# A change to a kernel

A Trainium2 kernel in raw Bass. Each change is traced through the code before it is run; then its result is given, and at the end why.

## The inputs

From the reference program:

~~~python
D_MODEL = 1024
BATCH = 1
SEQ = 128
DEPTH = 1
DEC_BATCH = 1
DEC_SEQ = 1024
PAST_LEN = 128
GRID_W = 64
D_MIX = D_MODEL
HEAD_DIM = 64
ATTN_WIDTH = D_MIX // 2
HYENA_WIDTH = D_MIX - ATTN_WIDTH
N_HEADS = ATTN_WIDTH // HEAD_DIM
N_KV_HEADS = 2
GQA_GROUP = N_HEADS // N_KV_HEADS
HY_GROUP_DIM = 64
HY_GROUPS = HYENA_WIDTH // HY_GROUP_DIM
ROPE_THETA = 10000.0
ROPE_FREQS = HEAD_DIM // 4
Q_BLOCK = 128
HY_ORDER = 2
HY_SHORT = 3
HY_DIRS = 2
HY_BANDS = 16
HY_POS_DIM = 1 + 2 * HY_BANDS
HY_FILTER_HIDDEN = 64
HY_DECAY_MIN = 3.0
HY_DECAY_MAX = 15.0
N_GROUPS = 4
EXPERTS_PER_GROUP = 8
N_EXPERTS = N_GROUPS * EXPERTS_PER_GROUP
TOP_K_INNER = 2
EXPERT_FF = D_MODEL // 4
Q_DIM = N_HEADS * HEAD_DIM
KV_DIM = N_KV_HEADS * HEAD_DIM
IN_WIDTH = Q_DIM + 2 * KV_DIM + (HY_ORDER + 1) * HYENA_WIDTH
DEEPNORM_ALPHA = (2.0 * DEPTH) ** 0.25
DEEPNORM_BETA = (8.0 * DEPTH) ** -0.25
EPS = 1e-6
kernel_name = 'hybrid_gqa_hyena_hmoe_diffusion_step'
~~~

The reference program's inputs, by name, type and shape:

~~~text
x_prompt: float32 [1, 128, 1024]
x_sample: float32 [1, 1024, 1024]
c: float32 [1, 1024]
cache_k: float32 [1, 1, 128, 2, 64]
cache_v: float32 [1, 1, 128, 2, 64]
c_ctx: float32 [1024]
w_mod: float32 [1, 1024, 6144]
b_mod: float32 [1, 6144]
w_in: float32 [1, 1024, 2304]
q_gain: float32 [1, 64]
k_gain: float32 [1, 64]
attn_out_gain: float32 [1, 512]
hy_short_w: float32 [1, 3, 1536]
hy_short_b: float32 [1, 1536]
hy_f_w1: float32 [1, 33, 64]
hy_f_b1: float32 [1, 64]
hy_f_w2: float32 [1, 64, 64]
hy_f_b2: float32 [1, 64]
hy_f_w3: float32 [1, 64, 2048]
hy_freq: float32 [1, 64]
hy_decay: float32 [1, 2048]
hy_skip: float32 [1, 2, 512]
hy_out_gain: float32 [1, 512]
w_out: float32 [1, 1024, 1024]
ln1_g: float32 [1, 1024]
ln1_b: float32 [1, 1024]
router_grp_w: float32 [1, 1024, 4]
router_grp_b: float32 [1, 4]
router_exp_w: float32 [1, 1024, 32]
router_exp_b: float32 [1, 32]
exp_w_gate: float32 [1, 32, 1024, 256]
exp_w_up: float32 [1, 32, 1024, 256]
exp_w_down: float32 [1, 32, 256, 1024]
ln2_g: float32 [1, 1024]
ln2_b: float32 [1, 1024]
~~~

## The kernel

This version passes the check below. Parts that the changes do not touch are left out, as marked.

~~~python
from contextlib import ExitStack
import concourse.bass as bass
import numpy as np
from concourse import mybir
ALU = mybir.AluOpType
ACT = mybir.ActivationFunctionType
AX = mybir.AxisListType
F32 = mybir.dt.float32
F32R = mybir.dt.float32r
I32 = mybir.dt.int32
P = 128
D = 1024
KT = D // P
LAT = 1024
CTX = 128
NLAT = LAT // P
NTILE = NLAT + 1
T = LAT + CTX
HEADS, KV, HD = 8, 2, 64
GQA = HEADS // KV
QKVW = (HEADS + 2 * KV) * HD
HW = 512
IN_W = QKVW + 3 * HW
CHUNK = 256
MOD_CHUNKS = 6 * D // CHUNK
COND_CHUNKS = 2 * D // CHUNK
QKV_CHUNKS = QKVW // CHUNK
HY_CHUNKS = 3 * HW // CHUNK
HALF = HW // 2
PASSES = 4
MODS_AFTER = (3, 3, 3, 3, 2, 2)
FEATS = 3 * HW // P
POS = 33
HID = 64
NEXP, EPG, NGRP = 32, 8, 4
FF = 256
ROUTE_W = NGRP + NEXP
MAX_BLOCKS = 50
ALPHA = 2.0 ** 0.25
EPS = 1e-6
NCLS = 9
CCLS = 2
C1, C2, C3 = (float(np.cos(np.pi * m / 8)) for m in (1, 2, 3))
ROUND_MAGIC = 12582912.0
TWO_PI_HI = 6.28125
TWO_PI_LO = float(2 * np.pi - 6.28125)
PI_BELOW = 3.1415925
RSQRT_SEED = float(0x5F3759DF)
BIG = 1e30
WAY_MATS = 3 * NCLS + 2 * CCLS
N_MATS = 2 * WAY_MATS
# ... lines 52 to 65 left out
def position_features():
    cols = []
    for length in (LAT, CTX):
        t = np.arange(length, dtype=np.float64) / length
        ang = 2.0 * np.pi * t[None, :] * np.arange(1, 17)[:, None]
        cols.append(np.concatenate([t[None, :], np.sin(ang), np.cos(ang)], 0))
    return np.ascontiguousarray(np.concatenate(cols, 1).astype(np.float32))
def negative_times():
    t = np.arange(P, dtype=np.float64)[:, None]
    lat = -(t + P * np.arange(NLAT)[None, :]) / LAT
    return np.ascontiguousarray(np.concatenate([lat, -t / CTX], 1).astype(np.float32))
def rotary_tables():
    t = np.arange(LAT)
    inv = 10000.0 ** (-np.arange(16) / 16.0)
    ang = np.stack([(t // 64)[:, None] * inv, (t % 64)[:, None] * inv], 1)
    cos = np.stack([np.cos(ang)] * 2, 2).reshape(LAT, HD)
    sin = np.stack([-np.sin(ang), np.sin(ang)], 2).reshape(LAT, HD)
    both = np.stack([cos, sin], 1).reshape(NLAT, P, 2, HD).transpose(1, 0, 2, 3)
    return np.ascontiguousarray(both.astype(np.float32))
def small_tables():
    eye, one = np.eye(P), np.ones((P, P))
    upper = np.triu(np.ones((P, P)), 1)
    row = np.broadcast_to(np.arange(P), (P, P))
    tok = np.arange(P)[:, None] + P * np.arange(32)[None, :]
    return np.ascontiguousarray(np.concatenate([eye, one, upper, row, tok], 1).astype(np.float32))
class Columns:
    count = 0
    def __init__(self, nc, start, end, dt=F32):
        self.nc, self.at, self.end, self.dt = nc, start, end, dt
    def take(self, width, pattern=None, rows=P, **sizes):
        assert self.at + width <= self.end, (self.at, width, self.end)
        Columns.count += 1
        with ExitStack() as place:
            if self.at:
                place.enter_context(self.nc.sbuf_tensor(f"before{Columns.count}", [P, self.at], F32))
            tensor = place.enter_context(self.nc.sbuf_tensor(f"buffer{Columns.count}", [P, width], self.dt))
        self.at += -(-width // 16) * 16
        ap = tensor[0:rows, :]
        return ap.rearrange(pattern, **sizes) if pattern else ap
def build(nc, I, O):
    ctx = ExitStack()
    with ctx:
        SB_COLS = 53000
        PS = ctx.enter_context(nc.psum_tensor("PS", [P, 8 * 512], F32))
        def bank(b, width=512, rows=P, at=0):
            return PS[0:rows, 512 * b + at:512 * b + at + width]
        def dram(name, shape, dt=F32):
            return nc.dram_tensor(name, shape, dt, kind="Internal").ap()
        mod_d = dram("mod_rows", [2, 6 * D])
        spec_d = dram("filter_spectra", [2, NCLS + CCLS, 2, P, HW])
        h2_d = dram("moe_inputs", [T, D])
        slot_y_d = dram("slot_outputs", [MAX_BLOCKS * P, D])
        sems = {}
        def sem(name):
            if name not in sems:
                sems[name] = ctx.enter_context(nc.semaphore(name))
            return sems[name]
        keep = Columns(nc, 0, 4096)
        tables = keep.take(4 * P + 32)
        ident, ones, upper, row128 = (tables[:, P * i:P * (i + 1)] for i in range(4))
        token_no = tables[:, 4 * P:4 * P + 32]
        ntime = keep.take(NTILE)
        N_COLS = 36 + 12 + 8 + 8 + 16 + 16
        cols = keep.take(N_COLS)
        taps = cols[:, 0:36].rearrange("p (f w) -> p f w", w=3)
        tap_bias = cols[:, 36:48]
        skip_col = cols[:, 48:56].rearrange("p (o c) -> p o c", o=2)
        out_gain = cols[:, 56:64]
        bmod_col = cols[:, 64:80].rearrange("p (s k) -> p s k", s=2)
        cond = cols[:, 80:96].rearrange("p (c k) -> p c k", c=2)
        cond_silu = keep.take(16, "p (k c) -> p k c", c=2)
        mod_col = keep.take(32, "p (c s k) -> p c s k", c=2, s=2)
        qk_gain = keep.take(640)
        route_bias = keep.take(ROUTE_W)
        hid_cols = keep.take(P)
        w1_sb = keep.take(HID)
        col_v = keep.take(8)
        col_q = keep.take(8)
        col_t = keep.take(8)
        col_r = keep.take(16, "p (o i) -> p o i", o=2)
        col_s = keep.take(8)
        tap_s = keep.take(12 * 8, "p (f l w) -> p f l w", l=2, w=4)
        bias_ring = keep.take(CHUNK)
        mod_ring = keep.take(2 * CHUNK, "p (r n) -> p r n", r=2)
        decay_0 = keep.take(HW)
        stat = keep.take(3 * 144, "p (a n) -> p a n", a=3)
        logits = keep.take(NTILE * ROUTE_W, "p (t e) -> p t e", t=NTILE)
        slot_token = keep.take(MAX_BLOCKS).bitcast(I32)
        control = keep.take(64, rows=1).bitcast(I32)
        slot_of = keep.take(2 * NTILE).bitcast(I32)
        mix_w = keep.take(2 * NTILE, "p (c t) -> p c t", c=2)
        bn = keep.take(48)
        token_col = keep.take(2).bitcast(I32)
        MATS0, WR0, TOP0 = 4096, 12032, 27392
        mats = Columns(nc, MATS0, WR0).take(N_MATS * P, "p (m q) -> p m q", q=P)
        U0 = TOP0 + NTILE * QKVW
        low = Columns(nc, MATS0 + WAY_MATS * P, WR0)
        h2T = low.take(T)
        win = low.take(4 * HALF, "p (r c) -> p r c", r=4)
        sq = low.take(2 * HALF, "p (r c) -> p r c", r=2)
        sq_sum = low.take(2 * HALF, "p (l c) -> p l c", l=2)
        spec_out = low.take(3 * HALF, "p (r c) -> p r c", r=3)
        low = Columns(nc, WR0, TOP0)
        wring = low.take(2 * KT * CHUNK, "p (r k n) -> p r k n", r=2, k=KT)
        xT = low.take(KT * T, "p (k t) -> p k t", k=KT)
        w3 = low.take(4 * HW)
        top = Columns(nc, U0, SB_COLS)
        hbuf = top.take(2 * NTILE * HALF, "p (j d c) -> p j d c", j=NTILE, d=2)
        AF_f = top.take(16 * HW, "p (i c) -> p i c", i=16)
        TT_f = top.take(10 * HW, "p (i c) -> p i c", i=10)
        decay = [decay_0, top.take(HW)]
        feats = AF_f[0:POS, 0:3, :].rearrange("p i c -> p (i c)")[:, 0:T]
        h1T = AF_f[0:HID, 3:6, :].rearrange("p i c -> p (i c)")[:, 0:T]
        arg = AF_f[0:HID, 6:9, :].rearrange("p i c -> p (i c)")[:, 0:T]
        turns = AF_f[0:HID, 9:12, :].rearrange("p i c -> p (i c)")[:, 0:T]
        top = Columns(nc, TOP0, SB_COLS)
        qkv = top.take(NTILE * QKVW, "p (t n) -> p t n", t=NTILE)
        U = [top.take(NTILE * HW, "p (t n) -> p t n", t=NTILE) for _ in range(3)]
        TAIL0 = top.at
        uc = top.take(2 * T, "p (r t) -> p r t", r=2)
        rope = Columns(nc, 50560, SB_COLS)
        rot = rope.take(NLAT * 2 * HD, "p (t s d) -> p t s d", t=NLAT, s=2)
        qk_work = rope.take(640)
        swap = rope.take(640)
        low = Columns(nc, WR0, TOP0)
        AF_h = low.take(16 * HW, "p (i c) -> p i c", i=16)
        TT_h = low.take(10 * HW, "p (i c) -> p i c", i=10)
        prod = low.take(4 * HW, "p (i c) -> p i c", i=4)
        tail = Columns(nc, TAIL0, SB_COLS)
        gbuf = tail.take(4 * HW, "p (r i c) -> p r i c", r=2, i=2)
        wbuf = tail.take(4 * HW, "p (r i c) -> p r i c", r=2, i=2)
        low = Columns(nc, MATS0, TOP0, F32R)
        qT = low.take(HEADS * T, "p (h t) -> p h t", h=HEADS)
        kT = low.take(4 * 10 * P, "p (s v t) -> p s v t", s=2, v=KV)
        q_split = low.take(2 * 2 * HEADS * HD, "p (r h s d) -> p r h s d", r=2, h=HEADS, s=2)
        k_split = low.take(2 * 2 * KV * 2 * HD, "p (r s v c d) -> p r s v c d", r=2, s=2, v=KV, c=2)
        low = Columns(nc, low.at, TOP0)
        probs = low.take(2 * NTILE * P, "p (r n) -> p r n", r=2)
        probsT = low.take(2 * NTILE * P, "p (r t n) -> p r t n", r=2, t=NTILE)
        mix_sq = low.take(2 * HW, "p (s c) -> p s c", s=2)
        tail = Columns(nc, TAIL0, SB_COLS)
        attn = tail.take(NTILE * HW, "p (t n) -> p t n", t=NTILE)
        gates = Columns(nc, U0 + NTILE * HW, TAIL0)
# ... lines 209 to 271 left out
        YG, YN = 4, 3
        fin = Columns(nc, U0, TAIL0)
        yg = fin.take(YG * 2 * D, "p (r c n) -> p r c n", r=YG, c=2)
        acc = fin.take(YN * D, "p (r n) -> p r n", r=YN)
        ynorm = Columns(nc, TOP0, TOP0 + YN * D).take(YN * D, "p (r n) -> p r n", r=YN)
        rs = {"spec": [sem(f"spectrum_stored{r}") for r in range(3)]}
        N_ITEMS = 2 * NTILE
        CLS_ORDER = (0, 8, 4, 2, 6, 1, 3, 5, 7)
        PART_OF = {0: 1, 8: 1, 4: 1, 2: 2, 6: 2}
        SPEC_ITEMS = [(part, cls) for cls in (*range(NCLS, NCLS + CCLS), *CLS_ORDER) for part in range(2)]
        SPEC_EARLY, SPEC_MID, N_SPEC = 2 * (CCLS + 3), 2 * (CCLS + 5), len(SPEC_ITEMS)
        SPEC_STORED = [16 * len(range(r, PASSES * N_SPEC, 3)) for r in range(3)]
        def w3_taps(o, half, d):
            at = 2 * HW * d + HW * o + HALF * half
            return w3[:, at:at + HALF]
        def taps_bank(n):
            return bank(2 + n % 2, HALF)
        def spec_bank(m):
            return bank(m % 2, HALF)
        def qkv_bank(m):
            return bank(6 + m % 2, CHUNK)
        def mod_bank(c):
            return bank(6 + c % 2, CHUNK, rows=2) if c < COND_CHUNKS else bank(MOD_PLACE[c], CHUNK, rows=2)
        def mat(cls, kind):
            way, kind = divmod(kind, 3)
            if cls < NCLS:
                return mats[:, WAY_MATS * way + 3 * cls + kind, :]
            return mats[:, WAY_MATS * way + 3 * NCLS + 2 * (cls - NCLS) + kind // 2, :]
        QKV_AT = COND_CHUNKS
        HY_AT = [QKV_AT + QKV_CHUNKS + c + sum(MODS_AFTER[:c]) for c in range(HY_CHUNKS)]
        MOD_AT = [*range(COND_CHUNKS), *(HY_AT[c] + 1 + i for c in range(HY_CHUNKS) for i in range(MODS_AFTER[c]))]
        MOD_PLACE = {COND_CHUNKS + sum(MODS_AFTER[:c]) + i: i for c in range(HY_CHUNKS) for i in range(MODS_AFTER[c])}
        def ring(at):
            return wring[:, at % 2, :, :]
        def ring_count(at):
            return 16 * (at // 2 + 1)
        ATT = [(h, t) for t in range(NTILE) for h in range(HEADS)]
        SQUARE_AT = {8 * t + 9: t for t in range(NLAT)}
        NORM_AT = {8 * t + 10: t for t in range(NLAT)}
        block = ctx.enter_context(nc.Block())
        @block.sync
        def _(sp):
            def load(dst, src, s, **kw):
                return sp.dma_start(dst, src, **kw).then_inc(sem(s), 16)
            def load_decay(o):
                for d in range(2):
                    load(decay[d], I["hy_decay"][2 * HW * d + HW * o:2 * HW * d + HW * (o + 1)].partition_broadcast(P), "decay_loaded")
            w_mod = I["w_mod"].rearrange("(p k) n -> p k n", k=KT)
            w_in = I["w_in"].rearrange("(p k) n -> p k n", k=KT)
            def load_w_mod(c):
                at = MOD_AT[c]
                load(ring(at), w_mod[:, :, CHUNK * c:CHUNK * (c + 1)], f"w_loaded{at % 2}")
            def load_w_in(c, at):
                load(ring(at), w_in[:, :, CHUNK * c:CHUNK * (c + 1)], f"w_loaded{at % 2}")
# ... lines 326 to 336 left out
            for c in range(2, COND_CHUNKS):
                sp.wait_ge(sem("mod_product"), c - 1)
                load_w_mod(c)
            load(mats[:, 0:WAY_MATS, :], I["mats"][:, 0:WAY_MATS, :], "mats_loaded")
            for c in range(2):
                sp.wait_ge(sem("mod_product"), COND_CHUNKS - 1 + c)
                load_w_in(c, QKV_AT + c)
            for r in range(2):
                sp.wait_ge(sem(f"cond_stored{r}"), 16 * (COND_CHUNKS // 2))
            for c in range(2):
                for s in range(2):
# ... lines 348 to 354 left out
            load_decay(1)
            def mods_before(c):
                return COND_CHUNKS + sum(MODS_AFTER[:c])
            sp.wait_ge(sem("qkv_product"), 2 * NTILE)
            load_w_in(QKV_CHUNKS, HY_AT[0])
            sp.wait_ge(sem("tiles_transformed"), 3 * PASSES)
            load(rot, I["rot"], "rot_loaded")
            for c in range(HY_CHUNKS):
                for i in range(MODS_AFTER[c]):
                    m = mods_before(c) + i
                    if i >= 2:
                        sp.wait_ge(sem("mod_product"), m - 1)
                    elif i == 1:
                        sp.wait_ge(sem("feature_product"), 2 * (c + 1))
                    elif c:
                        sp.wait_ge(sem("mod_product"), m)
                    else:
                        sp.wait_ge(sem("qkv_product"), QKV_CHUNKS * NTILE)
                    load_w_mod(m)
                if c + 1 < HY_CHUNKS:
                    sp.wait_ge(sem("mod_product"), mods_before(c + 1) - 1)
                    load_w_in(QKV_CHUNKS + c + 1, HY_AT[c + 1])
            for r in range(3):
                sp.wait_ge(rs["spec"][r], SPEC_STORED[r])
            load(mats[:, WAY_MATS:, :], I["mats"][:, WAY_MATS:, :], "mats_loaded")
            for r in range(2):
                sp.wait_ge(sem(f"mod_stored{r}"), 16 * ((MOD_CHUNKS - COND_CHUNKS) // 2))
            sp.wait_ge(sem("tokens_product"), 3 * FEATS)
            for q in range(2 * (NCLS + CCLS)):
                if q >= 2:
# ... lines 385 to 398 left out
            def load_mod(dst, c, s, name):
                load(dst, mod_d[c, D * s:D * (s + 1)].partition_broadcast(P), name)
# ... lines 401 to 445 left out
        def _(pool):
            scales = 0
            pool.memset(h2T[HID:P, :], 0.0).then_inc(sem("pads_zero"), 1)
            pool.memset(w3[HID:P, :], 0.0).then_inc(sem("pads_zero"), 1)
            pool.wait_ge(sem("pads_zero"), 2)
            added = 0
# ... lines 452 to 461 left out
            for c in range(COND_CHUNKS, MOD_CHUNKS):
                at = CHUNK * c
                pool.dma_start(bias_ring[0:2, :], I["b_mod"][at:at + CHUNK].partition_broadcast(2)).then_inc(sem("bias_loaded"), 16)
                pool.wait_ge(sem("bias_loaded"), 16 * (c - COND_CHUNKS + 1))
                pool.wait_ge(sem("mod_copied"), c + 1)
                piece = mod_ring[0:2, c % 2, :]
                pool.tensor_tensor(piece, piece, bias_ring[0:2, :], ALU.add).then_inc(sem("mod_biased"), 1)
                pool.wait_ge(sem("mod_biased"), c - COND_CHUNKS + 1)
                if 4 * D <= at < 5 * D:
                    scales += 1
                    pool.tensor_scalar(piece, piece, 1.0, None, ALU.add).then_inc(sem("scale_raised"), 1)
                    pool.wait_ge(sem("scale_raised"), scales)
                pool.dma_start(mod_d[:, at:at + CHUNK], piece).then_inc(sem(f"mod_stored{c % 2}"), 16)
            pool.wait_ge(sem("hyena_done"), 1)
            pool.memset(zeros, 0.0).then_inc(sem("zeros_ready"), 1)
# ... lines 477 to 509 left out
            def gather_outputs(t):
                if t >= YG:
                    pool.wait_ge(sem("acc_ready"), t - YG + 1)
                for c in range(2):
                    at = NTILE * c + t
                    pool.indirect_dma_start(
                        out=yg[:, t % YG, c, :], out_offset=None, in_=slot_y_d[:, :],
                        in_offset=bass.IndirectOffsetOnAxis(ap=slot_of[:, at:at + 1], axis=0),
                    ).then_inc(sem(f"yg_loaded{t % YG}"), 16)
# ... lines 519 to 531 left out
        def _(act):
            steps = [0]
            def own(ins):
                steps[0] += 1
                ins.then_inc(sem("act_step"), 1)
                act.wait_ge(sem("act_step"), steps[0])
            def copy_mod(c):
                act.wait_ge(sem("mod_product"), c + 1)
                if c >= COND_CHUNKS + 2:
                    act.wait_ge(sem(f"mod_stored{c % 2}"), 16 * ((c - COND_CHUNKS) // 2))
                elif c >= 2:
                    act.wait_ge(sem(f"cond_stored{c % 2}"), 16 * (c // 2))
                act.copy(mod_ring[0:2, c % 2, :], mod_bank(c)).then_inc(sem("mod_copied"), 1)
                if c < COND_CHUNKS:
                    act.wait_ge(sem("mod_copied"), c + 1)
                    act.dma_start(mod_d[:, CHUNK * c:CHUNK * (c + 1)], mod_ring[0:2, c % 2, :]).then_inc(
                        sem(f"cond_stored{c % 2}"), 16)
            def hidden(layer):
                act.wait_ge(sem("arg_ready"), layer + 1)
                dst = h1T if layer == 0 else h2T[0:HID, :]
                act.activation(dst, arg, ACT.Sin).then_inc(sem("sine_ready"), 1)
            def decays(o):
                act.wait_ge(sem("decay_loaded"), 32 * (o + 1))
                for d in range(2):
                    own(act.activation(decay[d], decay[d], ACT.Abs))
            def window(p, i):
                n, (j, d), half = N_ITEMS * p + i, divmod(i, 2), p % 2
                if n >= 4:
                    act.wait_ge(sem("taps_ready"), n - 3)
                act.activation(win[:, n % 4, :], decay[d][:, HALF * half:HALF * (half + 1)], ACT.Exp,
                               scale=ntime[:, j:j + 1]).then_inc(sem("window_ready"), 1)
            def square(p, i):
# ... lines 564 to 575 left out
            def copy_spectrum(p, i):
                o, half = divmod(p, 2)
                m, (part, cls) = N_SPEC * p + i, SPEC_ITEMS[i]
                act.wait_ge(sem("spectrum_product"), m + 1)
                if m >= 3:
                    act.wait_ge(rs["spec"][m % 3], 16 * (m // 3))
                act.copy(spec_out[:, m % 3, :], spec_bank(m)).then_inc(sem("spectrum_copied"), 1)
                act.wait_ge(sem("spectrum_copied"), m + 1)
                act.dma_start(spec_d[o, cls, part, :, HALF * half:HALF * (half + 1)], spec_out[:, m % 3, :]).then_inc(
                    rs["spec"][m % 3], 16)
            def copy_qkv(m):
                c, t = divmod(m, NTILE)
                act.wait_ge(sem("qkv_product"), m + 1)
                act.copy(qkv[:, t, CHUNK * c:CHUNK * (c + 1)], qkv_bank(m)).then_inc(sem("qkv_copied"), 1)
            act.wait_ge(sem("small_loaded"), 16 * 4)
            act.activation(cond_silu[:, :, :], cond.rearrange("p c k -> p k c"), ACT.Silu).then_inc(sem("cond_ready"), 1)
            hidden(0)
            for c in range(4):
# ... lines 594 to 629 left out
                for i in range(2):
                    window(p + 1, i)
                for i in range(N_ITEMS):
                    if i + 2 < N_ITEMS:
                        window(p + 1, i + 2)
                    square(p + 1, i)
                    if i % 2 == 1 and SPEC_MID + i // 2 < N_SPEC:
                        copy_spectrum(p, SPEC_MID + i // 2)
            def copy_mods(c):
                for i in range(MODS_AFTER[c]):
                    copy_mod(COND_CHUNKS + sum(MODS_AFTER[:c]) + i)
            def square_qk(t):
                if t:
                    act.wait_ge(sem("qk_ready"), t)
                act.activation(qk_work, qkv[:, t, 0:640], ACT.Square).then_inc(sem("qk_squared"), 1)
            act.wait_ge(sem("qkv_copied"), QKV_CHUNKS * NTILE)
            act.wait_ge(sem("tiles_transformed"), 3 * PASSES)
            square_qk(0)
            for f in range(FEATS):
                if 1 <= f < NTILE:
                    square_qk(f)
                for i, tiles in enumerate(((0, 4), (4, 8), (8, 9))):
                    g = 3 * f + i
                    n = tiles[1] - tiles[0]
                    act.wait_ge(sem("tokens_product"), g + 1)
                    act.copy(U[f // 4][:, tiles[0]:tiles[1], P * (f % 4):P * (f % 4 + 1)],
                             bank(6 + g % 2, P * n).rearrange("p (t c) -> p t c", t=n)).then_inc(sem("tokens_copied"), 1)
                if f % 2 == 0:
# ... lines 658 to 676 left out
            def exponent(i):
                h, t = ATT[i]
                n = NTILE * P if t < NLAT else P
                act.wait_ge(sem("max_ready"), i + 1)
                if i >= 2:
                    act.wait_ge(sem("probs_transposed"), i - 1)
                act.activation(probs[:, i % 2, 0:n], PS[:, 0:n], ACT.Exp, bias=nmax[:, i:i + 1], scale=1.0,
                               accum_out=psums[:, i:i + 1]).then_inc(sem("exp_ready"), 1)
            def square_mixers(t):
                act.wait_ge(sem("attn_out"), HEADS * (t + 1))
                if t:
                    act.wait_ge(sem("mix_normed"), t)
                act.activation(mix_sq[:, 0, :], attn[:, t, :], ACT.Square).then_inc(sem("mix_squared"), 1)
                act.activation(mix_sq[:, 1, :], U[0][:, t, :], ACT.Square).then_inc(sem("mix_squared"), 1)
            exponent(0)
            for i in range(len(ATT)):
# ... lines 693 to 697 left out
                if i >= 2:
                    act.wait_ge(sem("attn_product"), i - 1)
                act.copy(probsT[:, i % 2, 0:n, :], bank(3, P * n).rearrange("p (t n) -> p t n", t=n)).then_inc(sem("probsT_a"), 1)
                if i in SQUARE_AT:
                    square_mixers(SQUARE_AT[i])
            square_mixers(NLAT)
            def gain_half(t):
                act.wait_ge(sem("mix_transposed"), t + 1)
                if t >= 2:
                    act.wait_ge(sem("mix_product"), t - 1)
                for k in range(4):
                    ins = act.activation(mixT[:, t % 2, k, :], bank(0, P, at=P * k), ACT.Copy, scale=out_gain[:, k:k + 1])
                ins.then_inc(sem("mixT_a"), 1)
            gain_half(0)
            for step in range(NTILE + 2):
# ... lines 713 to 718 left out
                if t >= 1:
                    act.wait_ge(sem("logit_product"), t)
                act.copy(h2Tt[:, :, :], PS[:, 1024:2048].rearrange("p (k n) -> p k n", k=KT)).then_inc(sem("h2T_ready"), 1)
            act.wait_ge(sem("group_shifted"), 1)
            act.activation(r_exp[:, :, :], r_g[:, :, :], ACT.Exp).then_inc(sem("group_exp"), 1)
# ... lines 724 to 734 left out
            with act.Fori(0, pairs) as i:
# ... lines 736 to 739 left out
                for u in range(2):
                    act.wait_ge(sem("block_done"), 2 * i + u + 3)
                    act.wait_ge(sem(f"slot_y_stored{u}"), 16 * i + 16)
                    act.copy(ybuf[:, u, 0:512], bank((6, 2)[u])).then_inc(sem("y_a"), 1)
                    act.wait_ge(sem("y_a"), 2 * i + u + 3)
                    act.wait_ge(sem("y_d"), 2 * i + u + 3)
                    act.dma_start(slot_y_d[bass.ds(256 * i + P * u, P), :], ybuf[:, u, :]).then_inc(sem(f"slot_y_stored{u}"), 16)
            def normalise(t):
                act.wait_ge(sem("stats_ready"), t + 1)
                if t >= YN:
                    act.wait_ge(sem(f"y_stored{t % YN}"), 16 * (t // YN))
                at = 16 * (t % YN)
                act.activation(ynorm[:, t % YN, :], acc[:, t % YN, :], ACT.Identity, bias=bn[:, at + 15:at + 16],
                               scale=bn[:, at + 14:at + 15]).then_inc(sem("ynorm_ready"), 1)
# ... lines 754 to 763 left out
        def _(pe):
            def mm(out, lhsT, rhs, start=True, stop=True):
                return nc.tensor.matmul(out, lhsT, rhs, start=start, stop=stop)
            def turn(out, in_):
                return nc.tensor.transpose(out, in_, ident)
            def hidden(layer):
                w = w1_sb[0:POS, :] if layer == 0 else hid_cols[0:HID, 0:HID]
                x = feats if layer == 0 else h1T
                if layer:
                    pe.wait_ge(sem("sine_ready"), 1)
                for c in range(3):
                    n = min(512, T - 512 * c)
                    last = mm(bank(c, n, rows=HID), w, x[:, 512 * c:512 * c + n])
                last.then_inc(sem("hidden_product"), 1)
            def modulation(c):
                at = MOD_AT[c]
                pe.wait_ge(sem(f"w_loaded{at % 2}"), ring_count(at))
                if c >= 2:
                    pe.wait_ge(sem("mod_copied"), c - 1)
                for k in range(KT):
                    last = mm(mod_bank(c), cond_silu[:, k, :], ring(at)[:, k, :], k == 0, k == KT - 1)
                last.then_inc(sem("mod_product"), 1)
            def taps(p, i):
                n, (j, d), (o, half) = N_ITEMS * p + i, divmod(i, 2), divmod(p, 2)
                if n >= 2:
                    pe.wait_ge(sem("taps_ready"), n - 1)
                mm(taps_bank(n), h2T[:, P * j:P * (j + 1)], w3_taps(o, half, d)).then_inc(sem("taps_product"), 1)
            def norms(p):
                pe.wait_ge(sem("sq_added"), 16 * (p + 1))
                if p:
                    pe.wait_ge(sem("norms_taken"), p)
                for lc in range(2):
                    for b in range(2):
                        last = mm(bank(4 + b, 1, at=lc), sq_sum[:, lc, P * b:P * (b + 1)], ones[:, 0:1])
                last.then_inc(sem("norm_product"), 1)
            def skip_rows(p):
                pe.wait_ge(sem("skip_scaled"), p + 1)
                for lc in range(2):
                    for b in range(2):
                        last = mm(bank(4 + lc, P, rows=1, at=HALF + P * b), col_s[:, 2 * b + lc:2 * b + lc + 1], ident)
                last.then_inc(sem("skip_row"), 1)
            def spectrum(p, i):
                m, (part, cls) = N_SPEC * p + i, SPEC_ITEMS[i]
                pe.wait_ge(sem("tiles_transformed"), 3 * p + (PART_OF.get(cls, 3) if cls < NCLS else 1))
                if m >= 2:
                    pe.wait_ge(sem("spectrum_copied"), m - 1)
                out, c = spec_bank(m), slice(HALF * part, HALF * (part + 1))
                if cls >= NCLS:
                    last = mm(out, mat(cls, 2 * part), hbuf[:, NLAT, part, :])
                elif cls in (0, 8):
                    last = mm(out, mat(cls, 2 * part), AF_f[:, cls, c])
                elif part == 0:
                    mm(out, mat(cls, 0), AF_f[:, cls, c], True, False)
                    last = mm(out, mat(cls, 1), AF_f[:, 8 + cls, c], False, True)
                else:
                    mm(out, mat(cls, 2), AF_f[:, cls, c], True, False)
                    last = mm(out, mat(cls, 0), AF_f[:, 8 + cls, c], False, True)
                last.then_inc(sem("spectrum_product"), 1)
            def project_qkv(m):
                c, t = divmod(m, NTILE)
                at = QKV_AT + c
                pe.wait_ge(sem(f"w_loaded{at % 2}"), ring_count(at))
                if m >= 2:
                    pe.wait_ge(sem("qkv_copied"), m - 1)
                for k in range(KT):
                    last = mm(qkv_bank(m), xT[:, k, P * t:P * (t + 1)], ring(at)[:, k, :], k == 0, k == KT - 1)
                last.then_inc(sem("qkv_product"), 1)
# ... lines 831 to 844 left out
            skip_rows(0)
            pe.wait_ge(sem("mod_copied"), COND_CHUNKS)
            pe.wait_ge(sem("hT_ready"), 2 * KT)
            pe.wait_ge(sem("mats_loaded"), 16)
# ... lines 849 to 865 left out
                    for i in range(SPEC_MID, N_SPEC):
                        spectrum(p, i)
                    continue
                for i in range(N_ITEMS):
                    taps(p + 1, i)
                    if i % 2 == 1 and SPEC_MID + i // 2 < N_SPEC:
                        spectrum(p, SPEC_MID + i // 2)
            pe.wait_ge(sem("spectrum_copied"), PASSES * N_SPEC)
            pe.wait_ge(sem("qkv_copied"), QKV_CHUNKS * NTILE)
            def to_tokens(f):
                pe.wait_ge(sem("conv_ready"), f + 1)
                for i, tiles in enumerate((range(0, 4), range(4, 8), range(8, 9))):
                    g = 3 * f + i
                    if g >= 2:
                        pe.wait_ge(sem("tokens_copied"), g - 1)
                    for a, t in enumerate(tiles):
                        last = turn(bank(6 + g % 2, P, at=P * a), uc[:, f % 2, P * t:P * (t + 1)])
                    last.then_inc(sem("tokens_product"), 1)
            for f in range(FEATS):
                at = HY_AT[f // 2]
                b = 3 * (f % 2)
                pe.wait_ge(sem(f"w_loaded{at % 2}"), ring_count(at))
                if f >= 2:
                    pe.wait_ge(sem("conv_ready"), f - 1)
                    pe.wait_ge(sem("mod_copied"), COND_CHUNKS + sum(MODS_AFTER[:f // 2]))
                for part, (t0, t1) in enumerate(((0, 512), (512, 1024), (1024, T))):
                    for k in range(KT):
                        last = mm(bank(b + part, t1 - t0), ring(at)[:, k, P * (f % 2):P * (f % 2 + 1)], xT[:, k, t0:t1],
                                  k == 0, k == KT - 1)
                last.then_inc(sem("feature_product"), 1)
                if f:
                    to_tokens(f - 1)
                if f % 2 == 1:
                    pe.wait_ge(sem("conv_ready"), f)
                    first = COND_CHUNKS + sum(MODS_AFTER[:f // 2])
                    for c in range(first, first + MODS_AFTER[f // 2]):
                        modulation(c)
            to_tokens(FEATS - 1)
            pe.wait_ge(sem("mod_copied"), MOD_CHUNKS)
            pe.wait_ge(sem("mats_loaded"), 32)
            def forward(o, idx):
                q = 11 * o + idx
                b = 2 * (q % 2)
                k = CLS_ORDER[idx] if idx < NCLS else idx
                pe.wait_ge(sem("z_transformed"), 3 * o + (PART_OF.get(k, 3) if k < NCLS else 1))
                if q >= 2:
# ... lines 912 to 964 left out
            def scores(i):
                h, t = ATT[i]
                v = h // GQA
                pieces = ((0, 512), (512, 1024), (1024, 1152)) if t < NLAT else ((1152, 1280),)
                if i:
                    pe.wait_ge(sem("exp_ready"), i)
                for s in range(2):
                    for a, (k0, k1) in enumerate(pieces):
                        last = mm(bank(a, k1 - k0), qT[:, h, P * t:P * (t + 1)], kT[:, s, v, k0:k1], s == 0, s == 1)
                last.then_inc(sem("scores_ready"), 1)
            def turn_probs(i):
                n = NTILE if ATT[i][1] < NLAT else 1
                pe.wait_ge(sem("exp_ready"), i + 1)
                if i:
                    pe.wait_ge(sem("probsT_a"), i)
                    pe.wait_ge(sem("probsT_d"), i)
                for k in range(n):
                    last = turn(PS[:, 1536 + P * k:1536 + P * (k + 1)], probs[:, i % 2, P * k:P * (k + 1)])
                last.then_inc(sem("probs_transposed"), 1)
            def values(i):
                h, t = ATT[i]
                pe.wait_ge(sem("probsT_a"), i + 1)
                pe.wait_ge(sem("probsT_d"), i + 1)
                if i >= 2:
                    pe.wait_ge(sem("attn_out"), i - 1)
                tiles = [*range(NLAT), None] if t < NLAT else [NLAT]
                for a, k in enumerate(tiles):
                    v = cache_v if k is None else qkv[:, k, (HEADS + KV) * HD:QKVW]
                    last = mm(bank(6 + i % 2, P), probsT[:, i % 2, a, :], v, a == 0, a == len(tiles) - 1)
                last.then_inc(sem("attn_product"), 1)
# ... lines 995 to 1003 left out
            def turn_mix(t):
                pe.wait_ge(sem("mix_normed"), t + 1)
                if t:
                    pe.wait_ge(sem("mixT_a"), t)
                    pe.wait_ge(sem("mixT_d"), t)
                for k in range(KT):
                    src = (attn if k < 4 else U[0])[:, t, P * (k % 4):P * (k % 4 + 1)]
                    last = turn(bank(k // 4, P, at=P * (k % 4)), src)
                last.then_inc(sem("mix_transposed"), 1)
            def project_mix(t):
                pe.wait_ge(sem("mixT_a"), t + 1)
                pe.wait_ge(sem("mixT_d"), t + 1)
                if t >= 2:
                    pe.wait_ge(sem("resid_ready"), t - 1)
                for c in range(2):
                    for k in range(KT):
                        last = mm(bank(4 + 2 * (t % 2) + c), mixT[:, t % 2, k, :], w_out[:, k, 512 * c:512 * (c + 1)],
                                  k == 0, k == KT - 1)
                last.then_inc(sem("mix_product"), 1)
            def route(t):
                pe.wait_ge(sem("h2_ready"), t + 1)
                if t:
                    pe.wait_ge(sem("logits_ready"), t)
                for k in range(KT):
                    last = turn(bank(2 + k // 4, P, at=P * (k % 4)), h2buf[:, t % 2, P * k:P * (k + 1)])
                last.then_inc(sem("h2T_product"), 1)
                pe.wait_ge(sem("h2T_ready"), t + 1)
                for k in range(KT):
                    last = mm(bank(2, ROUTE_W), h2Tt[:, k, :], route_w[:, k, :], k == 0, k == KT - 1)
                last.then_inc(sem("logit_product"), 1)
# ... lines 1034 to 1083 left out
        def _(dve):
            steps = [0]
            def own(ins):
                steps[0] += 1
                ins.then_inc(sem("dve_step"), 1)
                dve.wait_ge(sem("dve_step"), steps[0])
            counts = {}
            def give(ins, name):
                counts[name] = counts.get(name, 0) + 1
                ins.then_inc(sem(name), 1)
                dve.wait_ge(sem(name), counts[name])
            def tt(out, a, b, op):
                return dve.tensor_tensor(out, a, b, op)
            def add(out, a, b):
                own(tt(out, a, b, ALU.add))
            def sub(out, a, b):
                own(tt(out, a, b, ALU.subtract))
            def scaled(out, a, s):
                own(dve.tensor_scalar(out, a, s, None, ALU.mult))
            def axpy(out, a, s, b, op=ALU.add):
                own(dve.scalar_tensor_tensor(out, a, s, b, ALU.mult, op))
            def rsqrt(out, v, tmp):
                own(dve.tensor_scalar(out.bitcast(I32), v.bitcast(I32), -0.5, RSQRT_SEED, ALU.mult, ALU.add))
                for scale in (1.0, 2.0, 16.0):
                    if out.shape[-1] == 1:
                        own(dve.scalar_tensor_tensor(tmp, out, out, v, ALU.mult, ALU.mult))
                    else:
                        own(tt(tmp, out, out, ALU.mult))
                        own(tt(tmp, tmp, v, ALU.mult))
                    own(dve.scalar_tensor_tensor(out, tmp, -3.0 * scale * scale, out, ALU.add, ALU.mult))
                own(dve.tensor_scalar(out, out, -1.0 / 8192, None, ALU.mult))
# ... lines 1115 to 1225 left out
            def weigh_taps(p):
                for i in range(N_ITEMS):
                    n, (j, d) = N_ITEMS * p + i, divmod(i, 2)
                    if p and i == 16:
                        dve.wait_ge(sem("spectrum_product"), N_SPEC * (p - 1) + 2 * CCLS)
                    dve.wait_ge(sem("taps_product"), n + 1)
                    dve.wait_ge(sem("window_ready"), n + 1)
                    out = tt(hbuf[:, j, d, :], taps_bank(n), win[:, n % 4, :], ALU.mult)
                    if d == 1 and j in (0, NLAT):
                        own(out)
                        out = dve.memset(hbuf[0:1, j, d, :], 0.0)
                    give(out, "taps_ready")
            def normalise_taps(p):
                o, half = divmod(p, 2)
                v, r, tmp = col_v[:, 0:4], col_q[:, 0:4], col_t[:, 0:4]
                dve.wait_ge(sem("norm_product"), p + 1)
                give(dve.tensor_scalar(v.rearrange("p (b l) -> p b l", l=2),
                                       PS[:, 2048:3072].rearrange("p (b c) -> p b c", b=2)[:, :, 0:2], EPS, None, ALU.add), "norms_taken")
                rsqrt(r, v, tmp)
                own(dve.tensor_copy(col_r[:, o, :].rearrange("p (l b) -> p b l", l=2)[:, 2 * half:2 * half + 2, :],
                                    r.rearrange("p (b l) -> p b l", l=2)))
                s = col_s[:, 0:4]
                own(tt(s, v, r, ALU.mult))
                s = s.rearrange("p (b l) -> p b l", l=2)
                give(tt(s, s, skip_col[:, o, 2 * half:2 * half + 2].unsqueeze(2).broadcast_to([P, 2, 2]), ALU.mult), "skip_scaled")
                dve.wait_ge(sem("skip_row"), p + 1)
                own(tt(hbuf[0:1, 0, 0, :], hbuf[0:1, 0, 0, :], bank(4, HALF, rows=1, at=HALF), ALU.add))
                own(tt(hbuf[0:1, NLAT, 0, :], hbuf[0:1, NLAT, 0, :], bank(5, HALF, rows=1, at=HALF), ALU.add))
            def transform_taps(p):
                dve.wait_ge(sem("square_ready"), N_ITEMS * (p + 1))
                if p:
                    dve.wait_ge(sem("spectrum_product"), N_SPEC * p)
                add(hbuf[:, :, 0, :], hbuf[:, :, 0, :], hbuf[:, :, 1, :])
                axpy(hbuf[:, :, 1, :], hbuf[:, :, 1, :], -2.0, hbuf[:, :, 0, :])
                transform_tiles(AF_f, TT_f, hbuf[:, 0:NLAT, :, :].rearrange("p j d c -> p j (d c)"), "tiles_transformed")
            weigh_taps(0)
            dve.wait_ge(sem("mod_col_loaded"), 64)
            own(tt(mod_col, mod_col, bmod_col.unsqueeze(1).broadcast_to([P, 2, 2, KT]), ALU.add))
            give(dve.tensor_scalar(mod_col[:, :, 1, :], mod_col[:, :, 1, :], 1.0, None, ALU.add), "mod_col_ready")
            for p in range(PASSES):
                if p:
                    weigh_taps(p)
                normalise_taps(p)
                transform_taps(p)
            for lc in range(2):
                own(dve.tensor_copy(tap_s[:, 0:4, lc, 0:3], taps[:, 0:4, :]))
                own(dve.tensor_copy(tap_s[:, 0:4, lc, 3], tap_bias[:, 0:4]))
                for o in range(2):
                    f = slice(4 * o + 4, 4 * o + 8)
                    r = col_r[:, o, 4 * lc:4 * lc + 4]
                    own(tt(tap_s[:, f, lc, 0:3], taps[:, f, :], r.unsqueeze(2).broadcast_to([P, 4, 3]), ALU.mult))
                    own(tt(tap_s[:, f, lc, 3], tap_bias[:, f], r, ALU.mult))
            dve.wait_ge(sem("spectrum_product"), PASSES * N_SPEC)
            heads = "p (h d) -> p h d"
            quarters = "p (h a s f) -> p h a s f"
            def norm_and_rotate(t):
# ... lines 1282 to 1284 left out
                dve.wait_ge(sem("qk_squared"), t + 1)
                own(dve.tensor_reduce(v, qk_work.rearrange(heads, h=10), AX.X, ALU.add))
                own(dve.tensor_scalar(v, v, 1.0 / HD, EPS, ALU.mult, ALU.add))
                rsqrt(r, v, tmp)
# ... lines 1289 to 1351 left out
            def maximum(i):
                n = NTILE * P if ATT[i][1] < NLAT else P
                dve.wait_ge(sem("scores_ready"), i + 1)
                give(dve.tensor_reduce(nmax[:, i:i + 1], PS[:, 0:n], AX.X, ALU.max, negate=True), "max_ready")
            def weighted(i):
                h, t = ATT[i]
                dve.wait_ge(sem("attn_product"), i + 1)
                own(dve.reciprocal(precip[:, i:i + 1], psums[:, i:i + 1]))
                v = HD * (h // GQA)
                give(dve.tensor_scalar(attn[:, t, HD * h:HD * (h + 1)], bank(6 + i % 2, HD, at=v), precip[:, i:i + 1], None,
                                       ALU.mult), "attn_out")
            def norm_mixers(t):
                v, r, tmp = (stat[:, i, 0:16] for i in range(3))
                dve.wait_ge(sem("mix_squared"), 2 * t + 2)
                own(dve.tensor_reduce(v, mix_sq[:, :, :].rearrange("p s (g d) -> p (s g) d", g=8), AX.X, ALU.add))
                own(dve.tensor_scalar(v, v, 1.0 / HD, EPS, ALU.mult, ALU.add))
                rsqrt(r, v, tmp)
                for src in range(2):
                    x = (attn, U[0])[src][:, t, :].rearrange("p (g d) -> p g d", g=8)
                    ins = tt(x, x, r[:, 8 * src:8 * src + 8].unsqueeze(2).broadcast_to([P, 8, HD]), ALU.mult)
                    own(ins) if src == 0 else give(ins, "mix_normed")
# ... lines 1373 to 1389 left out
            def gain_half(t):
                dve.wait_ge(sem("mix_transposed"), t + 1)
                if t >= 2:
                    dve.wait_ge(sem("mix_product"), t - 1)
                for k in range(4, 8):
                    ins = dve.tensor_scalar(mixT[:, t % 2, k, :], bank(1, P, at=P * (k - 4)), out_gain[:, k:k + 1], None, ALU.mult)
                    own(ins) if k < 7 else give(ins, "mixT_d")
            def moments(x, at=0):
                for c in range(2):
                    own(dve.bn_stats(bn[:, at + 6 * c:at + 6 * c + 6], x[:, 512 * c:512 * (c + 1)]))
                own(dve.bn_aggr(bn[:, at + 12:at + 14], bn[:, at:at + 12]))
                own(dve.tensor_scalar(bn[:, at + 13:at + 14], bn[:, at + 13:at + 14], EPS, None, ALU.add))
                rsqrt(bn[:, at + 14:at + 15], bn[:, at + 13:at + 14], bn[:, at + 15:at + 16])
            def first_norm(t):
                dve.wait_ge(sem("mix_product"), t + 1)
                b = 4 + 2 * (t % 2)
                own(tt(resid, PS[:, 512 * b:512 * (b + 2)], g1[int(t == NLAT)], ALU.mult))
                dve.wait_ge(sem(f"xres_loaded{t % 2}"), 16 * (t // 2 + 1))
                give(dve.scalar_tensor_tensor(resid, xres[:, t % 2, :], ALPHA, resid, ALU.mult, ALU.add), "resid_ready")
                if t:
                    dve.wait_ge(sem("h2_ready"), t)
                moments(resid)
                give(dve.tensor_scalar(xnorm, resid, bn[:, 12:13], bn[:, 14:15], ALU.subtract, ALU.mult), "xnorm_ready")
            def take_logits(t):
                dve.wait_ge(sem("logit_product"), t + 1)
                give(tt(logits[:, t, :], bank(2, ROUTE_W), route_bias, ALU.add), "logits_ready")
# ... lines 1416 to 1424 left out
            def first_largest(out, values, largest, eq, least, n):
                wide = [P, NTILE, n]
                own(tt(eq, values, largest.unsqueeze(2).broadcast_to(wide), ALU.is_equal))
                axpy(eq, eq, -64.0, row128[:, 0:n].unsqueeze(1).broadcast_to(wide))
                own(dve.tensor_reduce(least, eq, AX.X, ALU.min))
                own(tt(out, eq, least.unsqueeze(2).broadcast_to(wide), ALU.is_equal))
# ... lines 1431 to 1504 left out
            with dve.Fori(0, pairs) as i:
                for u in range(2):
                    dve.wait_ge(sem("x_transposed"), 2 * i + u + 3)
                    dve.tensor_copy(xgT[:, u, :, :], PS[:, 1024 * u:1024 * (u + 1)].rearrange("p (k n) -> p k n", k=KT)).then_inc(
                        sem("xT_ready"), 1)
                for u in range(2):
# ... lines 1511 to 1529 left out
def kernel(**inputs):
# ... lines 1531 to 1537 left out
    def columns(v):
        return v.reshape(-1, P).T
# ... lines 1540 to 1563 left out
    I = {k: nc.dram_tensor("in_" + k, list(v.shape), _mybir.dt.from_np(v.dtype), kind="ExternalInput").ap()
         for k, v in arrays.items()}
    shapes = {"ctx": [CTX, D], "lat": [LAT, D], "new_k": [CTX, KV * HD], "new_v": [CTX, KV * HD]}
    O = {k: nc.dram_tensor("out_" + k, s, F32, kind="ExternalOutput").ap() for k, s in shapes.items()}
# ... lines 1568 to 1573 left out
~~~

## The check

Each version is built for the chip and then run in the instruction-level simulator with its race detector on. The run must end, and the outputs must be finite and agree with the reference within bounds. A version can fail by a data race, a semaphore race, a deadlock, NaN or inf, wrong values, a read of memory that it has not written, or a refusal by the build. The simulator fills memory that was never written with NaN and refuses most reads of bytes that still belong to an earlier tile.

## Change 1, to the kernel above

~~~diff
--- before.py
+++ after.py
@@ -105,7 +105,7 @@
 def build(nc, I, O):
     ctx = ExitStack()
     with ctx:
-        SB_COLS = 53000
+        SB_COLS = 53200
         PS = ctx.enter_context(nc.psum_tensor("PS", [P, 8 * 512], F32))
         def bank(b, width=512, rows=P, at=0):
             return PS[0:rows, 512 * b + at:512 * b + at + width]
@@ -140,6 +140,7 @@
         hid_cols = keep.take(P)
         w1_sb = keep.take(HID)
         col_v = keep.take(8)
+        part_sum = keep.take(2)
         col_q = keep.take(8)
         col_t = keep.take(8)
         col_r = keep.take(16, "p (o i) -> p o i", o=2)
@@ -183,7 +184,8 @@
         U = [top.take(NTILE * HW, "p (t n) -> p t n", t=NTILE) for _ in range(3)]
         TAIL0 = top.at
         uc = top.take(2 * T, "p (r t) -> p r t", r=2)
-        rope = Columns(nc, 50560, SB_COLS)
+        cond_wide = Columns(nc, 52928, SB_COLS).take(KT * 32, "p (k m) -> p k m", k=KT)
+        rope = Columns(nc, 50560, 52928)
         rot = rope.take(NLAT * 2 * HD, "p (t s d) -> p t s d", t=NLAT, s=2)
         qk_work = rope.take(640)
         swap = rope.take(640)
@@ -291,7 +293,8 @@
         def qkv_bank(m):
             return bank(6 + m % 2, CHUNK)
         def mod_bank(c):
-            return bank(6 + c % 2, CHUNK, rows=2) if c < COND_CHUNKS else bank(MOD_PLACE[c], CHUNK, rows=2)
+            return bank(6 + c % 2, CHUNK, rows=2) if c < COND_CHUNKS else bank(MOD_PLACE[c], CHUNK, rows=2, at=CHUNK)
+        mod_parts = win.rearrange("p r c -> p (r c)").rearrange("p (r c) -> p r c", r=4)
         def mat(cls, kind):
             way, kind = divmod(kind, 3)
             if cls < NCLS:
@@ -363,16 +366,16 @@
                 for i in range(MODS_AFTER[c]):
                     m = mods_before(c) + i
                     if i >= 2:
-                        sp.wait_ge(sem("mod_product"), m - 1)
+                        sp.wait_ge(sem("parts_product"), m - 1 - COND_CHUNKS)
                     elif i == 1:
                         sp.wait_ge(sem("feature_product"), 2 * (c + 1))
                     elif c:
-                        sp.wait_ge(sem("mod_product"), m)
+                        sp.wait_ge(sem("parts_product"), m - COND_CHUNKS)
                     else:
                         sp.wait_ge(sem("qkv_product"), QKV_CHUNKS * NTILE)
                     load_w_mod(m)
                 if c + 1 < HY_CHUNKS:
-                    sp.wait_ge(sem("mod_product"), mods_before(c + 1) - 1)
+                    sp.wait_ge(sem("parts_product"), mods_before(c + 1) - 1 - COND_CHUNKS)
                     load_w_in(QKV_CHUNKS + c + 1, HY_AT[c + 1])
             for r in range(3):
                 sp.wait_ge(rs["spec"][r], SPEC_STORED[r])
@@ -546,6 +549,11 @@
                     act.wait_ge(sem("mod_copied"), c + 1)
                     act.dma_start(mod_d[:, CHUNK * c:CHUNK * (c + 1)], mod_ring[0:2, c % 2, :]).then_inc(
                         sem(f"cond_stored{c % 2}"), 16)
+            def copy_parts(c):
+                act.wait_ge(sem("parts_product"), c - COND_CHUNKS + 1)
+                if c >= COND_CHUNKS + 4:
+                    act.wait_ge(sem("mod_product"), c - 3)
+                act.copy(mod_parts[:, c % 4, :], bank(MOD_PLACE[c], CHUNK)).then_inc(sem("parts_copied"), 1)
             def hidden(layer):
                 act.wait_ge(sem("arg_ready"), layer + 1)
                 dst = h1T if layer == 0 else h2T[0:HID, :]
@@ -636,8 +644,11 @@
                     if i % 2 == 1 and SPEC_MID + i // 2 < N_SPEC:
                         copy_spectrum(p, SPEC_MID + i // 2)
             def copy_mods(c):
-                for i in range(MODS_AFTER[c]):
-                    copy_mod(COND_CHUNKS + sum(MODS_AFTER[:c]) + i)
+                first = COND_CHUNKS + sum(MODS_AFTER[:c])
+                for m in range(first, first + MODS_AFTER[c]):
+                    copy_parts(m)
+                for m in range(first, first + MODS_AFTER[c]):
+                    copy_mod(m)
             def square_qk(t):
                 if t:
                     act.wait_ge(sem("qk_ready"), t)
@@ -783,6 +794,19 @@
                 for k in range(KT):
                     last = mm(mod_bank(c), cond_silu[:, k, :], ring(at)[:, k, :], k == 0, k == KT - 1)
                 last.then_inc(sem("mod_product"), 1)
+            def modulation_parts(c):
+                at = MOD_AT[c]
+                pe.wait_ge(sem(f"w_loaded{at % 2}"), ring_count(at))
+                for half in range(2):
+                    for j in range(4):
+                        k = 2 * j + half
+                        last = nc.tensor.matmul(PS[32 * j:32 * j + 32, 512 * MOD_PLACE[c]:512 * MOD_PLACE[c] + CHUNK],
+                                                cond_wide[:, k, :], ring(at)[:, k, :], start=half == 0, stop=half == 1,
+                                                tile_position=(0, 32 * j))
+                last.then_inc(sem("parts_product"), 1)
+            def sum_parts(c):
+                pe.wait_ge(sem("parts_copied"), c - COND_CHUNKS + 1)
+                mm(mod_bank(c), part_sum, mod_parts[:, c % 4, :]).then_inc(sem("mod_product"), 1)
             def taps(p, i):
                 n, (j, d), (o, half) = N_ITEMS * p + i, divmod(i, 2), divmod(p, 2)
                 if n >= 2:
@@ -872,6 +896,7 @@
                         spectrum(p, SPEC_MID + i // 2)
             pe.wait_ge(sem("spectrum_copied"), PASSES * N_SPEC)
             pe.wait_ge(sem("qkv_copied"), QKV_CHUNKS * NTILE)
+            pe.wait_ge(sem("cond_wide_ready"), 1)
             def to_tokens(f):
                 pe.wait_ge(sem("conv_ready"), f + 1)
                 for i, tiles in enumerate((range(0, 4), range(4, 8), range(8, 9))):
@@ -899,7 +924,9 @@
                     pe.wait_ge(sem("conv_ready"), f)
                     first = COND_CHUNKS + sum(MODS_AFTER[:f // 2])
                     for c in range(first, first + MODS_AFTER[f // 2]):
-                        modulation(c)
+                        modulation_parts(c)
+                    for c in range(first, first + MODS_AFTER[f // 2]):
+                        sum_parts(c)
             to_tokens(FEATS - 1)
             pe.wait_ge(sem("mod_copied"), MOD_CHUNKS)
             pe.wait_ge(sem("mats_loaded"), 32)
@@ -1267,6 +1294,9 @@
                     weigh_taps(p)
                 normalise_taps(p)
                 transform_taps(p)
+            own(dve.tensor_reduce(part_sum, ident.rearrange("p (j m) -> p m j", j=4)[:, 0:2, :], AX.X, ALU.add))
+            own(dve.memset(cond_wide, 0.0))
+            give(dve.tensor_copy(cond_wide[:, :, 0:2], cond_silu), "cond_wide_ready")
             for lc in range(2):
                 own(dve.tensor_copy(tap_s[:, 0:4, lc, 0:3], taps[:, 0:4, :]))
                 own(dve.tensor_copy(tap_s[:, 0:4, lc, 3], tap_bias[:, 0:4]))
~~~

### Trace

1. The diff in order.
 - `SB_COLS` goes from 53000 to 53200.
 - `part_sum` takes 2 columns in `keep`.
 - `cond_wide` is placed at 52928, and `rope` now ends there.
 - `mod_bank(c)` for late chunks moves to columns 256..511 of its bank.
 - `mod_parts` is a four-slot view of `win`.
 - SP's ring waits move from `mod_product` to `parts_product`.
 - ACT gains `copy_parts`, and `copy_mods` now copies all parts and then all sums.
 - PE gains `modulation_parts`, `sum_parts` and a wait on `cond_wide_ready`; each chunk group runs its parts, then its sums.
 - DVE builds `part_sum` and `cond_wide` after the four filter passes.

2. Space. `keep` before the new take: tables 544, ntime 16, cols 96, cond_silu 16, mod_col 32, qk_gain 640, route_bias 48, hid_cols 128, w1 64 and col_v 16 give 1600. `part_sum` brings 1616. The rest (16, 16, 16, 16, 96, 256, 512, 512, 432, 336, 64, 64, 32, 32, 48, 16) adds 2464, giving 4080 of 4096. `rope` holds 1024+640+640 = 2304 of 2368. `cond_wide` ends at 53184 columns, which is 212736 bytes against about 208 KiB. It fits.

3. Does `cond_wide` share bytes with anything live? The filter layout from U0 = 27392+6912 = 34304 is hbuf 4608, AF_f 8192, TT_f 5120 and decay[1] 512, ending at 52736. That is below 52928. `uc` ends at 50432 and `rope` at 52864. Among the printed buffers live at that time, none reaches it.

4. Are the values right? `ident.rearrange("p (j m) -> p m j", j=4)[:, 0:2, :]` summed over j gives 1 where p mod 32 equals m. With it as lhsT [128, 2], output row m adds partitions m, 32+m, 64+m and 96+m. In `modulation_parts`, quadrant j receives k = 2j, then 2j+1. All eight k are covered once, and rows 2..31 come from the zeros of `cond_wide`. All 128 partitions of the bank columns are written before ACT copies them.

5. Do the four open accumulation groups in one bank clear one another? The Trainium skill's PSUM page puts the cleared region at bank times the quadrants written, with different quadrants independent. Each j owns one quadrant, at 32j, and its tile position (0, 32j) matches the output partition. The row tile is always 0, so the row-tile restriction does not arise. `sum_parts` starts a group in quadrant 0 only after `parts_copied`, so the cleared bits no longer matter.

6. PSUM banks across engines. MOD_PLACE is 0, 1, 2 within a group. At f = 1, PE waits `conv_ready` 1, so feature 0's banks 0..2 have been consumed; feature 1 uses banks 3..5. At f = 2, feature writes to bank 0 wait `mod_copied` 8+3 = 11, meaning every copy of the group is done. Within a group `sum_parts(c)` waits `parts_copied` c-7, and other chunks lie in other banks. `copy_mod(c)` waits `mod_product` c+1. No conflict remains here.

7. SP's weight ring. For m = 10 (c = 0, i = 2) the wait is `parts_product` 1, so chunk 8, the previous user of that slot parity, has been read. For c = 1, i = 0, m = 11: `parts_product` 3, chunk 10 finished. For the next w_in, `mods_before(1)-1-8` = 2, chunk 9 finished. Parts precede sums on PE, so these counts arrive with no dependence on SP; the counts hold.

8. Cycles among PE, ACT and DVE? For the first group, ACT does copy_parts 8, 9, 10 and PE has already queued the three parts. PE's `sum_parts(8)` needs `parts_copied` 1, then ACT's `copy_mod(8)` needs `mod_product` 9. For c = 12, `copy_parts` waits `mod_product` 9, which is chunk 8 from the previous group. DVE's `cond_wide_ready` depends only on its own work and `cond_silu`. Nothing circular is visible.

9. Is the first write of `mod_parts` safe against the window use of those bytes? ACT waits `tiles_transformed` 3*PASSES before the feature loop, and DVE's reads of `win` in `weigh_taps` come before that. So the old readers are finished.

10. Is the last use of `mod_parts` safe against later owners of those bytes? `win` lies in `low = Columns(nc, MATS0 + WAY_MATS * P, WR0)`. WAY_MATS = 27+4 = 31, so this starts at 4096+3968 = 8064. h2T takes 1152, and `win` occupies 9216..10240. `mats` spans 4096..12032, and its second half `mats[:, WAY_MATS:, :]` covers 8064..12032, which contains all of `win`.

11. Who loads that half, and after what? SP, after the chunk loop: `for r in range(3): sp.wait_ge(rs["spec"][r], SPEC_STORED[r])`, then `load(mats[:, WAY_MATS:, :], ...)`. The wait for `mod_stored` comes on the lines after the load. Last trip, c = 5: m = 22 waits `parts_product` 14; m = 23 (i = 1) waits `feature_product` 12, then `load_w_mod(23)`; no w_in follows. The spectrum stores belong to the filter passes, so those waits concern only earlier work. The mats load is therefore issued immediately behind the load of chunk 23's weights.

12. At that moment, what of chunks 22 and 23? PE must still wait `conv_ready` 11 and `w_loaded` for chunk 23, run both sets of parts, and ACT must still write `mod_parts` slots 22 % 4 = 2 and 23 % 4 = 3. PE then reads them in `sum_parts`. SP has observed at most `parts_product` 14 and `feature_product` 12; neither reports `parts_copied` 15 or 16, nor `mod_product` 23 or 24. Does PE's later `wait_ge(sem("mats_loaded"), 32)` help? It orders only PE's later work, `forward` and `inverse`, behind the DMA; ACT's copy and `sum_parts` have no relation with it.

13. So the DMA write of columns 9216..10240 and ACT's writes and PE's reads of slots 2 and 3 are unordered in either direction. If the DMA lands first, the copies damage the inverse-way matrices; if it lands between, the sums read matrix entries. In the version before, `win` had no access after the filter passes, so the spectrum waits sufficed.

14. Weighing. Layout, algebra, PSUM quadrants, ring counts and wait order close. The shared bytes of `win` and the second half of `mats` do not: an ACT write and an SP DMA write of the same SBUF bytes are without order on every schedule, and the detector should report it before values are compared. Wrong values would be the alternative face of the same fault. The forecast is a data race.

Verdict before the run: it fails with a data race (chance of passing: 4 in 100).

### Result

The version failed with a data race.

~~~text
RaceCondition: Single-core race (core 0)
WRITE(buffer30) without proper synchronization with prior op WRITE(buffer28) that updates mats_loaded to 32, but this WRITE only waited on mats_loaded >= 16. The prior op is SDMA packets on HWDGE queue of SP (qSPDynamicHW) engines 0,1,2,3,4,5,6,7,8,9,10,11,12,13,14,15 (#53 on engine 0).
Prior Instruction I-143 :  SP DMACopy wait:S[spectrum_stored2]>=464 out=[dt.float32@buffer28_set+3968:[[7936, 128], [1, 3968]]] in=[dt.float32@in_mats_set+3968:[[7936, 128], [1, 3968]]] queue=qSPDynamicHW mode=Copy oob_is_err=True cce_op=AluOpType.bypass single_packet=False ant_dge_precooked=True  update:S[mats_loaded]+=16
Current Instruction I-1983 : ACT TensorCopy wait:S[mod_product]>=19 out=[dt.float32@buffer30_set+512:[[1024, 128], [1, 256]]] in=[dt.float32@PS_set:[[4096, 128], [1, 256]]]  update:S[parts_copied]++1
~~~

## Why change 1 failed

Another version passed the same check. Against the failing version:

~~~diff
--- before.py
+++ after.py
@@ -294,7 +294,7 @@
             return bank(6 + m % 2, CHUNK)
         def mod_bank(c):
             return bank(6 + c % 2, CHUNK, rows=2) if c < COND_CHUNKS else bank(MOD_PLACE[c], CHUNK, rows=2, at=CHUNK)
-        mod_parts = win.rearrange("p r c -> p (r c)").rearrange("p (r c) -> p r c", r=4)
+        mod_parts = w3.rearrange("p (r c) -> p r c", r=8)
         def mat(cls, kind):
             way, kind = divmod(kind, 3)
             if cls < NCLS:
~~~

`mod_parts` is a view of `win`. `win` starts at column 8064 + 1152 = 9216 and ends at 10240, inside `mats[:, WAY_MATS:, :]` (8064 to 12032). SP loads that half after waiting only for `rs["spec"]`, with `load_w_mod(23)` just ahead of it. Before that, SP has seen at most `parts_product` 14 and `feature_product` 12, so `copy_parts(22)` and `copy_parts(23)` may still be to come.

The message names this pair. I-1983 writes offset 512, slot 22 % 4 = 2, after `mod_product` >= 19, which is `c - 3` for chunk 22. It is ordered only behind `mats_loaded` 16, while I-143 raises it to 32. The rule from the message is that the second write must be ordered behind the first.

In the passing kernel the printed code makes no access to `win` after the filter passes, so the spectrum waits were enough.

The repair, `mod_parts = w3.rearrange("p (r c) -> p r c", r=8)`, makes `mod_parts` a view of columns 25344 to 27392, of which the four slots `c % 4` use 25344 to 26368, outside `mats`. It removes the bytes shared with `mats` and is a cure.

A chip could be harmed: a copy landing after the load overwrites entries in the second half of `mats`. The Trainium skill's architecture page calls unsynchronised access to the same memory a real hazard. Not run on a chip.

The trace in hindsight. The forecast was right. Steps 10 to 13 decided it, with the right pair: the `mats` load against the copies for chunks 22 and 23.

Step 7 is false in "these counts arrive with no dependence on SP": `modulation_parts` waits on `w_loaded`, which SP's loads raise.

Step 8 is false in "`cond_wide_ready` depends only on its own work and `cond_silu`": on DVE it follows `transform_taps`, which waits on `square_ready` and `spectrum_product`.

Neither touches the finding. The message settles the overlap of slot 2. Slot 3 and the PE reads are not named and remain likely. The other version's pass settles, in the simulator, the doubts over PSUM quadrants, space and deadlock.

To carry over. When a change gives a reused buffer a later use, compare its columns with every later owner, and check that the owner's load waits for the new last access and not just for the old one.
